# A change to a kernel

A Trainium2 kernel in raw Bass. Each change is traced through the code before it is run; then its result is given, and at the end why.

## The inputs

From the reference program:

~~~python
D_MODEL = 1024
BATCH = 1
SEQ = 1024
DEPTH = 1
PLE_DIM = 256
N_HEADS = 16
N_KV_HEADS = 2
HEAD_DIM = 64
GROUP = N_HEADS // N_KV_HEADS
ATTN_WIDTH = N_HEADS * HEAD_DIM
KV_WIDTH = N_KV_HEADS * HEAD_DIM
CONV_WIDTH = D_MODEL
CONV_KERNEL = 31
WINDOW = 128
BLOCK = 128
ROPE_DIM = HEAD_DIM // 4
ROPE_THETA = 500000.0
N_BRANCH = 2
EPS = 1e-6
MAX_POS_OFFSET = 1024
COL_SIZES = (CONV_WIDTH, CONV_WIDTH, CONV_WIDTH,
             ATTN_WIDTH, KV_WIDTH, KV_WIDTH, ATTN_WIDTH,
             D_MODEL, D_MODEL)
IN_WIDTH = sum(COL_SIZES)
kernel_name = "hybrid_conformer_conv_swa_sink_gated_merge"
_drawn_inputs = setup_inputs
def setup_inputs(seed: int = 0) -> dict:
    key = jax.random.key(seed)
    ks = jax.random.split(key, 20)
    f32 = jnp.float32
    x = jax.random.normal(ks[0], (BATCH, SEQ, D_MODEL), f32)
    p = jax.random.normal(ks[1], (DEPTH, BATCH, SEQ, PLE_DIM), f32)
    offsets = jax.random.randint(ks[2], (BATCH, 1), 0, MAX_POS_OFFSET, dtype=jnp.int32)
    positions = offsets + jnp.arange(SEQ, dtype=jnp.int32)[None, :]
    w_in = jax.random.normal(ks[3], (DEPTH, D_MODEL, IN_WIDTH), f32) * D_MODEL ** -0.5
    ln_pre = 1.0 + 0.05 * jax.random.normal(ks[4], (DEPTH, D_MODEL), f32)
    ln_post = 1.0 + 0.05 * jax.random.normal(ks[5], (DEPTH, D_MODEL), f32)
    w_dw = jax.random.normal(ks[6], (DEPTH, CONV_KERNEL, CONV_WIDTH), f32) * CONV_KERNEL ** -0.5
    b_dw = 0.02 * jax.random.normal(ks[7], (DEPTH, CONV_WIDTH), f32)
    conv_ln_g = 1.0 + 0.05 * jax.random.normal(ks[8], (DEPTH, CONV_WIDTH), f32)
    conv_ln_b = 0.02 * jax.random.normal(ks[9], (DEPTH, CONV_WIDTH), f32)
    w_pw = jax.random.normal(ks[10], (DEPTH, CONV_WIDTH, CONV_WIDTH), f32) * CONV_WIDTH ** -0.5
    sinks = 0.5 * jax.random.normal(ks[11], (DEPTH, N_HEADS), f32)
    w_br_conv = jax.random.normal(ks[12], (DEPTH, CONV_WIDTH, D_MODEL), f32) * CONV_WIDTH ** -0.5
    w_br_attn = jax.random.normal(ks[13], (DEPTH, ATTN_WIDTH, D_MODEL), f32) * ATTN_WIDTH ** -0.5
    w_out = jax.random.normal(ks[14], (DEPTH, D_MODEL, D_MODEL), f32) * D_MODEL ** -0.5
    w_ple_gate = jax.random.normal(ks[15], (DEPTH, D_MODEL, D_MODEL), f32) * D_MODEL ** -0.5
    w_ple_proj = jax.random.normal(ks[16], (DEPTH, PLE_DIM, D_MODEL), f32) * PLE_DIM ** -0.5
    return {"x": x, "p": p, "positions": positions, "w_in": w_in, "ln_pre": ln_pre,
            "ln_post": ln_post, "w_dw": w_dw, "b_dw": b_dw, "conv_ln_g": conv_ln_g,
            "conv_ln_b": conv_ln_b, "w_pw": w_pw, "sinks": sinks, "w_br_conv": w_br_conv,
            "w_br_attn": w_br_attn, "w_out": w_out, "w_ple_gate": w_ple_gate,
            "w_ple_proj": w_ple_proj}
def setup_inputs(seed=0):
    import zlib
    import numpy as np
    out = dict(_drawn_inputs(seed))
    spreads = {}
    factors = {'conv_ln_b': 4.323, 'sinks': 8.0}
    for name, (base, spread) in spreads.items():
        noise = np.random.default_rng([zlib.crc32(name.encode()), seed]).standard_normal(out[name].shape)
        drawn = base * np.exp(spread * noise) if base else spread * noise
        out[name] = __import__('jax').numpy.asarray(drawn.astype(out[name].dtype))
    for name, factor in factors.items():
        out[name] = (out[name] * factor).astype(out[name].dtype)
    return out
~~~

## The kernel

This version passes the check below. Parts that the changes do not touch are left out, as marked.

~~~python
from contextlib import ExitStack
import concourse.bass as bass
from concourse import mybir
F32 = mybir.dt.float32
F32R = mybir.dt.float32r
I32 = mybir.dt.int32
U32 = mybir.dt.uint32
ALU = mybir.AluOpType
ACT = mybir.ActivationFunctionType
AX_X = mybir.AxisListType.X
P = 128
D = 1024
S = 1024
KT = D // P
HALF = 512
PLE_KT = 2
TAPS = 31
PAD = TAPS - 1
HEADS = 16
NB = S // P
HD = 64
# ... lines 22 to 28 left out
Q0 = 34
C0 = 42
D0 = 50
E0 = 58
F0 = 66
G0 = 74
H0 = 82
I0 = 98
TILES = 114
WTILES = 98
PLE_STEPS = 2
COL = {name: 8 * j for j, name in enumerate(("ln_pre", "ln_post", "ln_g", "ln_b", "b_dw"))}
COL_TAPS = 40
COL_INV = COL_TAPS + KT * TAPS
COL_SGN = COL_INV + 1
NCOL = COL_SGN + 1
def build(nc, dram):
    with ExitStack() as ctx:
        def sem(name):
            return ctx.enter_context(nc.semaphore(name))
        KB = 1024
        start = (nc.sbuf_base + 31) // 32 * 32
        RA, RB, RC, RD, RE = (start + 32 * KB * j for j in range(5))
        W = start + 160 * KB
        G = W + 24 * KB
        def at(name, shape, dt, offset):
            return nc.alloc_sbuf_tensor_at(name, [P] + shape, dt, offset=offset)
        h_hi = at("h_hi", [KT, S], F32R, RA)
        h_lo = at("h_lo", [KT, S], F32R, RB)
        ple_out = at("ple_out", [KT, S], F32, RB)
        conv = at("conv", [KT, S], F32, RC)
        qo = at("qo", [KT, S], F32, RD)
# ... lines 61 to 68 stand in the diff
        sin_t = at("sin_t", [S], F32, RE + 16 * KB)
        rtmp = at("rtmp", [S], F32, RE + 20 * KB)
        v_t = at("v_t", [S], F32, RE + 24 * KB)
        k_raw = at("k_raw", [S], F32, RE + 28 * KB)
# ... lines 73 to 77 left out
        o_hi = at("o_hi", [KT, S], F32R, RE)
        o_lo = at("o_lo", [KT, S], F32R, RD)
        merged = at("merged", [KT, S], F32, RA)
        c_hi = at("c_hi", [KT, S], F32R, RB)
        c_lo = at("c_lo", [KT, S], F32R, RC)
# ... lines 83 to 88 left out
        x1_lo = at("x1_lo", [KT, S], F32R, RD)
        result = at("result", [KT, S], F32, RA)
        w_raw = at("w_raw", [2, KT * P], F32, W)
        w_hi = at("w_hi", [2, KT * P], F32R, W + 8 * KB)
# ... lines 93 to 98 stand in the diff
        work = at("work", [S], F32, G + 12 * KB)
        square = at("square", [HALF], F32, G + 14 * KB)
        q_blk = at("q_blk", [KT, P], F32, G + 12 * KB)
        sums = at("sums", [S], F32, G + 16 * KB)
        ident = at("ident", [P], F32, G + 20 * KB)
        ones = at("ones", [P], F32, G + 20 * KB + 512)
        upper = at("upper", [P], F32, G + 21 * KB)
        upper_q = at("upper_q", [P], F32, G + 21 * KB + 512)
        cols = at("cols", [NCOL], F32, G + 22 * KB)
# ... lines 108 to 113 left out
        half_g, half_b, mean_sq, rstd, expo = (names[n] for n in ("half_g", "half_b", "mean_sq", "rstd", "expo"))
        sinks, smax, nmax, esink, denom, rden = (names[n] for n in ("sinks", "smax", "nmax", "esink", "denom", "rden"))
        assert small <= nc.sbuf_usable_end
        psg = ctx.enter_context(nc.psum_tensor("psg", [P, 2, S], F32))
        psb = ctx.enter_context(nc.psum_tensor("psb", [P, 4, HALF], F32))
# ... lines 119 to 123 left out
        w_hi_ready = sem("w_hi_ready")
        w_lo_ready = sem("w_lo_ready")
        tile_done = sem("tile_done")
        ps_free = [sem("ps_free0"), sem("ps_free1")]
        spilled = [sem("spilled0"), sem("spilled1")]
        ple_spilled = [sem(f"ple_spilled{k}") for k in range(KT)]
        gate_loaded = [sem("gate_loaded0"), sem("gate_loaded1")]
        tanh_ready = sem("tanh_ready")
        gated = sem("gated")
        vec = sem("vec")
        pool_own = sem("pool_own")
        sq_made = sem("sq_made")
# ... lines 136 to 143 left out
        var_summed = sem("var_summed")
# ... lines 145 to 148 left out
        bcast_done = sem("bcast_done")
        full_ready = sem("full_ready")
        hi_ready = sem("hi_ready")
        lo_ready = sem("lo_ready")
        conv_done = sem("conv_done")
        csum_done = sem("csum_done")
# ... lines 155 to 158 left out
        mean_done = sem("mean_done")
        centred = sem("centred")
        qk_raw = sem("qk_raw")
        rope_done = sem("rope_done")
# ... lines 163 to 172 left out
        pt_ready = sem("pt_ready")
        pv_done = sem("pv_done")
        o_ready = sem("o_ready")
        ln_scaled = sem("ln_scaled")
        ln_tanh = sem("ln_tanh")
        ln_full = sem("ln_full")
# ... lines 179 to 183 left out
        banks01 = psb[:, 0:2, :].rearrange("p b s -> p (b s)")
        def score_banks(gp):
            return psb[:, 2 * (gp % 2):2 * (gp % 2) + 2, :].rearrange("p b (h k) -> p (b h) k", h=2)
        def col(name, k):
            return cols[:, k + COL[name]:k + COL[name] + 1]
        class Chain:
            def __init__(self, eng, s):
                self.eng, self.s, self.base, self.n = eng, s, 0, 0
            def step(self, ins):
                ins.then_inc(self.s, 1)
                self.n += 1
            def wait(self):
                self.eng.wait_ge(self.s, self.base + self.n)
            def enter(self, i, per, first=0):
                self.before, self.per = self.base + self.n, per
                self.base, self.n = (i - first) * per + self.before, 0
            def leave(self, times):
                assert self.n == self.per, (self.n, self.per)
# ... lines 202 to 207 stand in the diff
            def load_weights(step, slot, need=None):
                if need is not None:
                    sp.wait_ge(w_lo_ready, need)
                sp.dma_start(w_raw[:, slot, :], WALL[:, step, :]).then_inc(w_loaded[slot], 16)
# ... lines 212 to 214 left out
            for k in range(3):
                sp.dma_start(conv[:, k, :], XT[:, k, :]).then_inc(x_loaded[k], 16)
            load_weights(1, 1)
            for k in range(3, KT):
                sp.dma_start(conv[:, k, :], XT[:, k, :]).then_inc(x_loaded[k], 16)
# ... lines 220 to 239 left out
        def _(pe):
# ... lines 241 to 254 left out
            def first_pair():
                order = [(0, 0)] + [(slot, k - slot) for k in range(1, KT - 2) for slot in range(2)]
                order += [(0, KT - 2), (0, KT - 1)] + [(1, k) for k in range(KT - 3, KT)]
                for slot, k in order:
# ... lines 259 to 263 left out
                    for n, (w, r) in enumerate(((w_hi, h_hi), (w_lo, h_hi), (w_hi, h_lo))):
                        for h in range(2):
                            mm = nc.tensor.matmul(psg[:, slot, h * HALF:(h + 1) * HALF], w[:, slot, k * P:(k + 1) * P],
# ... lines 267 to 270 left out
            def tile(a2, j, rhs_hi, rhs_lo, ready=None, halves=(0, 1), beside=None):
                pe.wait_ge(w_lo_ready, a2 * 2 + (j + PLE_STEPS + 1))
                pe.wait_ge(ps_free[j], a2 + 4)
                product(j, rhs_hi, rhs_lo, ready, wslot=j, halves=halves, beside=beside)
            def pairs(first, last, rhs_hi, rhs_lo, ready=None, halves=(0, 1)):
                with pe.Fori(first // 2, last // 2) as i:
                    tile(i, 0, rhs_hi, rhs_lo, ready, halves)
                    tile(i, 1, rhs_hi, rhs_lo, None, halves)
            def norm_pair(first, rhs_hi, rhs_lo, ready, half, n):
# ... lines 280 to 287 left out
                tile(first // 2, 1, rhs_hi, rhs_lo, None, (half,), roots)
            def mean_square(ready, count, blocks=range(NB)):
                pe.wait_ge(ready, count)
                for c in blocks:
# ... lines 292 to 300 stand in the diff
            def p_tile_ready(k):
                pe.wait_ge(p_lo_ready, k + 1)
            pe.wait_ge(init_done, 1)
            for t in range(KT):
                if t % 4 == 0:
                    pe.wait_ge(w_lo_ready, t // 4 + 1)
                if t >= 2:
                    pe.wait_ge(ps_free[t % 2], t // 2)
                product(t % 2, p_hi, p_lo, kts=PLE_KT, wslot=t // 4, wk=(t % 4) * PLE_KT,
                        beside=p_tile_ready if t == 0 else None)
                if t == 4:
                    mean_square(sq_used, KT)
                if t == 5:
# ... lines 314 to 334 stand in the diff
                        pe.wait_ge(qk_ready, n * 2 + (3 if g or not first else 2))
                    for par in range(2):
                        if g == 1:
                            pe.wait_ge(prev_used, n * 4 + (par + 1))
                        elif not first and par == 0:
                            pe.wait_ge(pt_ready, n * 4)
                        elif not first:
                            pe.wait_ge(o_ready, n * 2)
                        for j in range(4):
# ... lines 344 to 346 left out
                            mm = nc.tensor.matmul(psb[:, 2 * par + j // 2, c + (P if first else 0):c + 2 * P],
# ... lines 348 to 350 left out
                def transposes(g):
# ... lines 352 to 356 left out
                    for gp in (2 * g, 2 * g + 1):
                        for j in range(4):
                            mm = nc.tensor.transpose(psb[:, gp % 2, j * P:(j + 1) * P], probs[:, 4 * gp + j, :], ident[:])
# ... lines 360 to 374 left out
            def attention(n, slot, c2, second=False):
                scores, _, _ = block_stages(n)
                _, last_transposes, last_outputs = block_stages(n - 1, second)
                def beside(k):
# ... lines 379 to 388 left out
            scores, _, _ = block_stages(0, True)
# ... lines 390 to 396 left out
            _, last_transposes, last_outputs = block_stages(NB - 1)
            def attention_end(k):
                if k == 2:
                    last_transposes(0)
                elif k == 4:
                    last_outputs(0)
# ... lines 403 to 414 stand in the diff
            pairs(H0, H0 + KT, m_hi, m_lo, 4 * KT, (0,))
            H1, I1 = H0 + KT, I0 + KT
            norm_pair(H1, m_hi, m_lo, None, 1, 3)
# ... lines 418 to 420 left out
            pairs(I1, TILES, x1_hi, x1_lo, 6 * KT, (1,))
        @block.gpsimd
        def _(pool):
# ... lines 424 to 487 stand in the diff
                act.nop(nofuse=True)
            def high(a2, j):
                act.wait_ge(w_loaded[j % 2], (a2 + j // 2) * 16 + 32)
                act.wait_ge(tile_done, a2 * 2 + (j + KT - 1))
                nc.scalar.activation(w_hi[:, j % 2, :], w_raw[:, j % 2, :], ACT.Copy).then_inc(w_hi_ready, 1)
            def product_done(a2, j):
                act.wait_ge(tile_done, a2 * 2 + (j + KT + 1))
            def read_out(a2, j):
                act.wait_ge(ps_free[j], a2 + 5)
            def split_high(dst, k, src, scale=1.0):
                settled()
                nc.scalar.activation(dst[:, k, :], src, ACT.Copy, scale=scale).then_inc(hi_ready, 1)
# ... lines 500 to 578 left out
            nc.scalar.activation(v_t[:], cos_t[:], ACT.Sin, scale=0.5).then_inc(sin_ready, 1)
            with act.Fori(1, KT) as i:
                glu_and_merge(i)
            product_done(K_TILE // 2, 0)
            nc.scalar.activation(k_raw[:], psg[:, 0, :], ACT.Copy).then_inc(qk_raw, 1)
            high(K_TILE // 2, 2)
# ... lines 585 to 595 stand in the diff
            query_pair(0)
            act.wait_ge(rope_done, 1)
            for g in range(2):
                for half in range(2):
                    act.dma_start(kdup[half * HD:(half + 1) * HD, g, :], k_raw[g * HD:(g + 1) * HD, :]).then_inc(k_dup, 16)
# ... lines 601 to 608 stand in the diff
            nc.scalar.activation(kblk[:, :, P:], kdup[:, :, 0:P], ACT.Copy).then_inc(qk_ready, 1)
            query_pair(KT // 2 - 1)
            act.wait_ge(rope_done, 1 + KT)
            nc.scalar.activation(q_blk[:, KT // 2:, :], qo[:, KT // 2:, 0:P], ACT.Copy).then_inc(qk_ready, 1)
            def load_qk(n):
                settled()
                nc.scalar.activation(q_blk[:], qo[:, :, bass.ds(n * P, P)], ACT.Copy).then_inc(qk_ready, 1)
                settled()
                nc.scalar.activation(kblk[:], kdup[:, :, bass.ds(n * P - P, 2 * P)], ACT.Copy).then_inc(qk_ready, 1)
# ... lines 618 to 625 left out
            def attention(n, first, last, c2, slot):
# ... lines 627 to 652 left out
                exps(3)
                product_done(c2, slot)
# ... lines 655 to 664 stand in the diff
                read_out(c2, slot)
                spill(GATES[:, n + KT, :], slot)
            c2 = C0 // 2
# ... lines 668 to 670 left out
            with act.Fori(1, NB // 2 - 1) as i:
                attention(i * 2, False, False, i + c2, 0)
                attention(i * 2 + 1, False, False, i + c2, 1)
            attention(NB - 2, False, False, c2 + NB // 2 - 1, 0)
# ... lines 675 to 709 stand in the diff
                    m = i * 2 + j
                    load_gate(m + KT, j, a2)
                    read_out(a2, j)
                    split_high(y_hi, m, work[:], 0.5)
                    high(a2, j + 2)
            with act.Fori(0, KT // 2) as i:
                a2 = i + G0 // 2
                for j in range(2):
                    m = i * 2 + j
                    load_gate(m + 2 * KT, j, a2)
                    act.wait_ge(full_ready, m + (2 * KT + 1))
                    split_high(m_hi, m, merged[:, m, :], 0.5)
                    high(a2, j + 2)
            def x_back(h, k):
                act.dma_start(ring_h[:, 0, k % 2, :], XT[:, k, h * HALF:(h + 1) * HALF]).then_inc(x_again[k % 2], 16)
            def ple_back(h, m, j):
                act.dma_start(ring_h[:, 1, j, :], PLE[:, m, h * HALF:(h + 1) * HALF]).then_inc(ple_loaded[j], 16)
            for k in range(2):
# ... lines 728 to 743 left out
            def gate_tile(a2, j, m, h, more=True, again=True):
                half = slice(h * HALF, (h + 1) * HALF)
                product_done(a2, j)
                act.wait_ge(gated, m + (h * KT + 1))
                if again:
                    ple_back(*again)
                nc.scalar.activation(tanh_h[:], psg[:, j, half], ACT.Tanh, scale=0.5).then_inc(ps_free[j], 1)
                if more:
                    high(a2, j + 2)
# ... lines 753 to 771 left out
        def _(dve):
            own = Chain(dve, vec)
# ... lines 774 to 797 stand in the diff
                if k == 0:
                    nc.vector.tensor_copy(sums[:], sq[:]).then_inc(sq_used, 1)
# ... lines 800 to 811 stand in the diff
                if k < KT:
                    stt(conv[:, k, :], conv[:, k, :], col("ln_pre", k), banks01, ALU.mult, ALU.mult).then_inc(full_ready, 1)
# ... lines 814 to 819 stand in the diff
            own.step(nc.vector.tensor_scalar(cos_t[:], v_t[:], cols[:, COL_INV:COL_INV + 1], None, ALU.mult))
            own.wait()
            own.step(nc.vector.tensor_scalar(sin_t[:], cos_t[:], 0.15915494309189535, MAGIC, ALU.mult, ALU.add))
            own.wait()
            own.step(nc.vector.tensor_scalar(sin_t[:], sin_t[:], MAGIC, None, ALU.subtract))
            for part in TWO_PI:
                own.wait()
# ... lines 827 to 851 stand in the diff
                dve.wait_ge(trig_ready, 2)
                dve.nop(nofuse=True)
                nc.vector.stream_shuffle(rtmp[:], psg[:, slot, :], swap).then_inc(ps_free[slot], 1)
                dve.wait_ge(ps_free[slot], free)
                own.step(nc.vector.tensor_tensor(rtmp[:], rtmp[:], sin_t[:], ALU.mult))
# ... lines 857 to 873 stand in the diff
                def maxima(gp):
                    hs = slice(4 * gp, 4 * gp + 4)
                    dve.wait_ge(cur_copied, n * 4 + (gp + 1))
                    if first:
                        stt(probs[:, hs, :], heads(upper_q[:], 4), NEG, probs[:, hs, :], ALU.mult, ALU.add).then_inc(prev_used, 1)
# ... lines 879 to 902 left out
                def split_window(g):
                    for gp in (2 * g, 2 * g + 1):
# ... lines 905 to 911 left out
                        own.wait()
                        nc.vector.tensor_tensor(cur, ps, prev, ALU.subtract).then_inc(pt_ready, 1)
# ... lines 914 to 917 left out
                normalise(0)
                split_window(0)
# ... lines 920 to 930 stand in the diff
                own.enter(i, 2 * 16, 1)
# ... lines 932 to 975 stand in the diff
                    m = i * 2 + j
# ... lines 977 to 982 stand in the diff
            own.step(nc.vector.memset(sums[:], 0.0))
            own.wait()
            def add_square(a2, j, m, h):
                half = slice(h * HALF, (h + 1) * HALF)
                dve.wait_ge(ps_free[j], a2 + 5)
                dve.wait_ge(sq_used, m + (h + 1) * KT)
                nc.vector.tensor_tensor(sums[:, half], sums[:, half], square[:], ALU.add).then_inc(sq_used, 1)
            def x1_full(h, k):
                half = slice(h * HALF, (h + 1) * HALF)
                dve.wait_ge(bcast_done, 3 + h)
# ... lines 993 to 1006 left out
            def gate_tile(a2, j, m, h):
                half = slice(h * HALF, (h + 1) * HALF)
                dve.wait_ge(ps_free[j], a2 + 5)
                dve.wait_ge(ple_loaded[j], (a2 - (I0 // 2 - 1)) * 16)
                dve.wait_ge(out_ready, m + (h * KT + 1))
                stt(square[:], tanh_h[:], 1.0, ring_h[:, 1, j, :], ALU.add, ALU.mult).then_inc(gated, 1)
                dve.wait_ge(gated, m + (h * KT + 2))
# ... lines 1014 to 1025 stand in the diff
            dve.sem_inc(out_ready, 1)
            for m in range(KT):
                if m == 0:
# ... lines 1029 to 1038 stand in the diff
           w_pw, sinks, w_br_conv, w_br_attn, w_out, w_ple_gate, w_ple_proj):
    import numpy as np
    import concourse.bacc as bacc
# ... lines 1042 to 1047 left out
    first = np.stack([glu, val, gconv, gattn], axis=2).reshape(P, 4 * KT, KT * P)
# ... lines 1049 to 1052 left out
    taps = np.asarray(w_dw)[0].reshape(TAPS, KT, P).transpose(2, 1, 0).reshape(P, KT * TAPS)
# ... lines 1054 to 1056 left out
    cols = np.concatenate([per_tile(a) for a in (ln_pre, ln_post, conv_ln_g, conv_ln_b, b_dw)] +
# ... lines 1058 to 1078 left out
~~~

## The check

Each version is built for the chip and then run in the instruction-level simulator with its race detector on. The run must end, and the outputs must be finite and agree with the reference within bounds. A version can fail by a data race, a semaphore race, a deadlock, NaN or inf, wrong values, a read of memory that it has not written, or a refusal by the build. The simulator fills memory that was never written with NaN and refuses most reads of bytes that still belong to an earlier tile. The race detector takes semaphore waits and drains, with what follows from them, as order. Queue order serves between TensorE's matmuls and transposes, except in the row-tile case below; on another engine it does not order a compute instruction's write after an earlier compute instruction's read, whatever the distance. It also counts as data races, when nothing orders them, two engines on one PSUM bank and 32-partition quadrant, reads included; two matmuls from different row tiles of one tiling mode into one bank and quadrant; and two Pool instructions in which different Q7 cores both read or both write the same 16 partitions, the cores being counted from each operand's start partition. A wait on an engine's compute instruction covers its earlier compute instructions. Most reads of SBUF or PSUM bytes last written under another tensor's name are refused, padding included.

## Change 1, to the kernel above

~~~diff
--- before.py
+++ after.py
@@ -61,8 +61,8 @@
         p_raw = at("p_raw", [PLE_KT, S], F32, RD)
         p_hi = at("p_hi", [PLE_KT, S], F32R, RD + 8 * KB)
         p_lo = at("p_lo", [PLE_KT, S], F32R, RD + 16 * KB)
-        u_off = RD + 24 * KB
-        u = at("u", [PAD + S], F32, u_off)
+        u_size = (4 * (PAD + S) + 31) // 32 * 32
+        u = [at(f"u{j}", [PAD + S], F32, RD + 32 * KB - u_size * (2 - j)) for j in range(2)]
         kdup = at("kdup", [2, S], F32, RE)
         vkeys = at("vkeys", [NB, P], F32, RE + 8 * KB)
         cos_t = at("cos_t", [S], F32, RE + 12 * KB)
@@ -93,6 +93,7 @@
         w_lo = at("w_lo", [2, KT * P], F32R, W + 16 * KB)
         tanh_t = at("tanh_t", [S], F32, G)
         diag = at("diag", [NB, P], F32, G)
+        diag_ln = at("diag_ln", [NB, P], F32, G + 4 * KB)
         tanh_h = at("tanh_h", [HALF], F32, G + 2 * KB)
         ring_h = at("ring_h", [2, 2, HALF], F32, G + 4 * KB)
         ring = at("ring", [2, S], F32, G + 4 * KB)
@@ -202,6 +203,8 @@
                 self.base, self.n = self.before + self.per * times, 0
         def x1_beside(m):
             return range((m - 2) * 3 // 2, min(KT, (m - 1) * 3 // 2)) if m >= 2 else ()
+        def norm_beside(m):
+            return ((0,), (1, 2), (3,), (4, 5), (6,), (7,), (), ())[m]
         block = ctx.enter_context(nc.Block())
         @block.sync
         def _(sp):
@@ -292,9 +295,9 @@
                     mm = nc.tensor.matmul(psb[:, 2, c:c + 1], sums[:, c * P:(c + 1) * P], ones[:, 0:1],
                                           start=True, stop=True)
                 mm.then_inc(msq_done, 1)
-            def broadcast(n, banks=(0, 1)):
+            def broadcast(n, banks=(0, 1), source=diag):
                 pe.wait_ge(diag_ready, n)
-                dg = diag[:].rearrange("p c q -> p (c q)")
+                dg = source[:].rearrange("p c q -> p (c q)")
                 for h, bank in enumerate(banks):
                     mm = nc.tensor.matmul(psb[:, bank, :], ones[:], dg[:, h * HALF:(h + 1) * HALF], start=True, stop=True)
                 mm.then_inc(bcast_done, 1)
@@ -314,21 +317,16 @@
                     broadcast(1)
             first_pair()
             pairs(A0 + 2, Q0, h_hi, h_lo)
-            def conv_mean_and_values(k):
+            def turn_values(k):
                 if k != 1:
                     return
-                pe.wait_ge(csum_done, KT + 1)
-                for h in range(2):
-                    mm = nc.tensor.matmul(psb[:, h, :], ones[:], sums[:, h * HALF:(h + 1) * HALF], start=True, stop=True)
-                mm.then_inc(mean_done, 1)
                 pe.wait_ge(ps_free[1], 4 + V_TILE // 2 + 1)
                 for c in range(NB):
                     mm = nc.tensor.transpose(psb[:, 2 + c // 4, (c % 4) * P:(c % 4 + 1) * P], v_t[:, c * P:(c + 1) * P], ident[:])
                 mm.then_inc(v_turned, 1)
             tile(Q0 // 2, 0, h_hi, h_lo)
-            tile(Q0 // 2, 1, h_hi, h_lo, beside=conv_mean_and_values)
+            tile(Q0 // 2, 1, h_hi, h_lo, beside=turn_values)
             pairs(Q0 + 2, C0, h_hi, h_lo)
-            pe.wait_ge(centred, KT)
             def block_stages(n, first=False):
                 def scores(g):
                     if g == 0 or first:
@@ -403,12 +401,20 @@
                     last_transposes(1)
                 elif k == 6:
                     last_outputs(1)
-                elif k == 7:
-                    pe.wait_ge(o_ready, 2 * NB)
-                    mean_square(var_summed, KT + 1)
+            def conv_mean(k):
+                if k != 1:
+                    return
+                pe.wait_ge(csum_done, KT + 1)
+                pe.wait_ge(pt_ready, 4 * NB)
+                pe.wait_ge(o_ready, 2 * NB)
+                for h in range(2):
+                    mm = nc.tensor.matmul(psb[:, h, :], ones[:], sums[:, h * HALF:(h + 1) * HALF], start=True, stop=True)
+                mm.then_inc(mean_done, 1)
             tile(D0 // 2, 0, h_hi, h_lo, beside=attention_end)
-            tile(D0 // 2, 1, h_hi, h_lo, beside=lambda k: broadcast(2) if k == 4 else None)
-            pairs(D0 + 2, E0, h_hi, h_lo)
+            tile(D0 // 2, 1, h_hi, h_lo, beside=conv_mean)
+            pairs(D0 + 2, D0 + 6, h_hi, h_lo)
+            tile(D0 // 2 + 3, 0, h_hi, h_lo, beside=lambda k: mean_square(var_summed, KT + 1) if k == 1 else None)
+            tile(D0 // 2 + 3, 1, h_hi, h_lo, beside=lambda k: broadcast(2, source=diag_ln) if k == 1 else None)
             pairs(E0, F0, o_hi, o_lo, KT)
             pairs(F0, G0, c_hi, c_lo, 2 * KT)
             pairs(G0, H0, y_hi, y_lo, 3 * KT)
@@ -424,64 +430,22 @@
             own = Chain(pool, pool_own)
             nc.gpsimd.memset(ones[:], 1.0).then_inc(init_done, 1)
             own.step(nc.gpsimd.memset(expo[:], -0.5))
-            def low_part(step, slot):
-                pool.wait_ge(w_hi_ready, step + 1)
-                nc.gpsimd.tensor_tensor(w_lo[:, slot, :], w_raw[:, slot, :], w_hi[:, slot, :].bitcast(F32),
-                                        ALU.subtract).then_inc(w_lo_ready, 1)
-            def low(a2, j):
-                low_part(a2 * 2 + (PLE_STEPS + j), j % 2)
             def rsqrt(n, c=slice(0, NB)):
                 pool.wait_ge(msq_ready, n)
                 own.wait()
                 nc.gpsimd.tensor_tensor(rstd[:, c], mean_sq[:, c], expo[:, c], ALU.pow).then_inc(rstd_ready, 1)
-            def add_conv(i):
-                pool.wait_ge(conv_done, i + 2)
-                pool.wait_ge(csum_done, i + 1)
-                nc.gpsimd.tensor_tensor(sums[:], sums[:], conv[:, i, :], ALU.add).then_inc(csum_done, 1)
-            pool.wait_ge(w_lo_ready, 1)
-            low_part(1, 1)
             rsqrt(1)
             nc.gpsimd.memset(sums[:], 0.0).then_inc(csum_done, 1)
-            for j in range(6):
-                low(0, j)
             pool.wait_ge(sin_ready, 1)
             own.step(nc.gpsimd.tensor_tensor(cos_t[:], v_t[:], v_t[:], ALU.mult))
             own.wait()
             nc.gpsimd.tensor_scalar(cos_t[:], cos_t[:], -2.0, 1.0, ALU.mult, ALU.add).then_inc(trig_ready, 1)
             nc.gpsimd.tensor_scalar(sin_t[:], sin_t[:], cols[:, COL_SGN:COL_SGN + 1], None, ALU.mult).then_inc(trig_ready, 1)
-            with pool.Fori(1, KT) as i:
-                low(i * 2, 2)
-                add_conv(i - 1)
-                low(i * 2, 3)
-                low(i * 2, 4)
-                low(i * 2, 5)
-            low(Q0 // 2, 0)
-            add_conv(KT - 1)
-            low(Q0 // 2, 1)
             pool.wait_ge(mean_done, 1)
             nc.gpsimd.memset(sums[:], 0.0).then_inc(var_summed, 1)
-            pool.wait_ge(spilled[1], 16 * 8)
-            with pool.Fori(0, KT // 2) as i:
-                low(i + Q0 // 2 + 1, 0)
-                low(i + Q0 // 2 + 1, 1)
-                for j in range(2):
-                    c = i * 2 + j
-                    pool.wait_ge(centred, c + 1)
-                    pool.wait_ge(var_summed, c + 1)
-                    nc.gpsimd.tensor_tensor(ring[:, 1, :], conv[:, c, :], conv[:, c, :], ALU.mult).then_inc(sq_made, 1)
-                    pool.wait_ge(sq_made, c + 1)
-                    nc.gpsimd.tensor_tensor(sums[:], sums[:], ring[:, 1, :], ALU.add).then_inc(var_summed, 1)
-            def lows(first, last):
-                with pool.Fori(first // 2, last // 2) as i:
-                    low(i, 0)
-                    low(i, 1)
-            lows(Q0 + 10, D0 + 2)
             rsqrt(2)
-            lows(D0 + 2, H0 + KT + 2)
             rsqrt(3, slice(0, NB // 2))
-            lows(H0 + KT + 2, I0 + 2)
             rsqrt(4, slice(NB // 2, NB))
-            lows(I0 + 2, TILES)
         @block.scalar
         def _(act):
             def settled():
@@ -585,11 +549,11 @@
             product_done(K_TILE // 2, 1)
             act.wait_ge(trig_ready, 1)
             nc.scalar.activation(v_t[:], psg[:, 1, :], ACT.Copy).then_inc(ps_free[1], 1)
-            def query_pair(i):
+            def query_pair(i, conv_over=False):
                 for j in range(2):
                     high(i + Q0 // 2, j + 1)
                     product_done(i + Q0 // 2, j)
-                    if j == 0:
+                    if conv_over:
                         act.wait_ge(conv_done, KT + 1)
                     settled()
                     nc.scalar.activation(qo[:, i * 2 + j, :], psg[:, j, :], ACT.Copy).then_inc(qk_raw, 1)
@@ -601,8 +565,8 @@
             act.wait_ge(v_turned, 1)
             nc.scalar.activation(vkeys[:].rearrange("p c d -> p (c d)"), psb[:, 2:4, :].rearrange("p b s -> p (b s)"),
                                  ACT.Copy).then_inc(v_ready, 1)
-            with act.Fori(1, KT // 2 - 1) as i:
-                query_pair(i)
+            query_pair(1)
+            query_pair(2, True)
             act.wait_ge(rope_done, 1 + KT // 2)
             act.wait_ge(k_dup, 64)
             nc.scalar.activation(q_blk[:, 0:KT // 2, :], qo[:, 0:KT // 2, 0:P], ACT.Copy).then_inc(qk_ready, 1)
@@ -655,10 +619,10 @@
                 if not first:
                     act.wait_ge(ps_free[1 - slot], c2 + 4 + slot)
                 nc.scalar.activation(tanh_t[:], psg[:, slot, :], ACT.Tanh, scale=0.5).then_inc(tanh_ready, 1)
+                high(c2, slot + 2)
                 if not last:
                     load_qk(n + 1)
                 outputs(0)
-                high(c2, slot + 2)
                 outputs(1)
                 if not last:
                     load_v(n + 1)
@@ -675,35 +639,47 @@
             attention(NB - 1, False, True, c2 + NB // 2 - 1, 1)
             act.wait_ge(spilled[0], 16 * 12)
             act.wait_ge(spilled[1], 16 * 12)
-            with act.Fori(0, KT // 2) as i:
-                a2 = i + D0 // 2
-                for j in range(2):
-                    m = i * 2 + j
-                    product_done(a2, j)
-                    act.wait_ge(full_ready, m + KT)
-                    act.wait_ge(bcast_done, 2)
-                    nc.scalar.activation(tanh_t[:], psg[:, j, :], ACT.Tanh, scale=0.5).then_inc(tanh_ready, 1)
-                    high(a2, j + 2)
-                    act.wait_ge(full_ready, m + (KT + 1))
-                    split_high(o_hi, m, qo[:, m, :], 0.5)
-                    act.wait_ge(ln_scaled, m + 1)
-                    act.wait_ge(ln_full, m + 1 if j == 0 else m)
-                    settled()
-                    nc.scalar.activation(ring[:, j, :], conv[:, m, :], ACT.Tanh, bias=half_b[:, bass.ds(m, 1)],
-                                         scale=half_g[:, bass.ds(m, 1)]).then_inc(ln_tanh, 1)
-            act.wait_ge(ln_full, KT + 1)
+            def square_conv(c):
+                act.wait_ge(centred, c + 1)
+                if c >= 2:
+                    act.wait_ge(var_summed, c)
+                nc.scalar.activation(ring[:, c % 2, :], conv[:, c, :], ACT.Square).then_inc(sq_made, 1)
+            for m in range(KT):
+                a2, j = (D0 + m) // 2, m % 2
+                product_done(a2, j)
+                act.wait_ge(full_ready, m + KT)
+                nc.scalar.activation(tanh_t[:], psg[:, j, :], ACT.Tanh, scale=0.5).then_inc(tanh_ready, 1)
+                high(a2, j + 2)
+                act.wait_ge(full_ready, m + (KT + 1))
+                split_high(o_hi, m, qo[:, m, :], 0.5)
+                if m < KT // 2:
+                    square_conv(2 * m)
+                    square_conv(2 * m + 1)
             def load_gate(r, slot, a2):
                 act.wait_ge(ps_free[slot], a2 + 4)
                 act.dma_start(ring[:, slot, :], GATES[:, r, :]).then_inc(gate_loaded[slot], 16)
-            with act.Fori(0, KT // 2) as i:
-                a2 = i + E0 // 2
-                for j in range(2):
-                    m = i * 2 + j
-                    load_gate(m, j, a2)
-                    if j == 0:
-                        act.wait_ge(tile_done, E0 + KT)
-                    split_high(c_hi, m, conv[:, m, :], 0.5)
-                    high(a2, j + 2)
+            def norm_tanh(k):
+                act.wait_ge(ln_scaled, k + 1)
+                if k >= 2:
+                    act.wait_ge(ln_full, k - 1)
+                nc.scalar.activation((tanh_t, work)[k % 2][:], conv[:, k, :], ACT.Tanh, bias=half_b[:, k:k + 1],
+                                     scale=half_g[:, k:k + 1]).then_inc(ln_tanh, 1)
+            def c_high(k):
+                act.wait_ge(ln_full, k + 1)
+                split_high(c_hi, k, conv[:, k, :], 0.5)
+            act.wait_ge(bcast_done, 2)
+            for m in range(KT):
+                a2, j = (E0 + m) // 2, m % 2
+                load_gate(m, j, a2)
+                if m == 0:
+                    act.wait_ge(tile_done, E0 + KT)
+                for k in norm_beside(m):
+                    norm_tanh(k)
+                    if k > 0:
+                        c_high(k - 1)
+                high(a2, j + 2)
+                if m == KT - 1:
+                    c_high(KT - 1)
             with act.Fori(0, KT // 2) as i:
                 a2 = i + F0 // 2
                 for j in range(2):
@@ -774,24 +750,30 @@
             stt = nc.vector.scalar_tensor_tensor
             def product_done(a2, j):
                 dve.wait_ge(tile_done, a2 * 2 + (j + KT + 1))
+            def low(step, slot):
+                dve.wait_ge(w_hi_ready, step + 1)
+                nc.vector.tensor_tensor(w_lo[:, slot, :], w_raw[:, slot, :], w_hi[:, slot, :].bitcast(F32),
+                                        ALU.subtract).then_inc(w_lo_ready, 1)
+            def tile_low(t):
+                low(t + PLE_STEPS, t % 2)
             def split_low(dst, hi, k, src, count, scale=1.0):
                 dve.wait_ge(hi_ready, count)
                 stt(dst[:, k, :], src, scale, hi[:, k, :].bitcast(F32), ALU.mult, ALU.subtract).then_inc(lo_ready, 1)
             def variance(n, c=slice(0, NB)):
                 dve.wait_ge(msq_done, n)
                 nc.vector.tensor_scalar(mean_sq[:, c], psb[:, 2, c], 1.0 / D, EPS, ALU.mult, ALU.add).then_inc(msq_ready, 1)
-            def diagonal(n, c=slice(0, NB)):
+            def diagonal(n, c=slice(0, NB), into=diag):
                 k = c.stop - c.start
                 dve.wait_ge(rstd_ready, n)
-                nc.vector.tensor_tensor(diag[:, 0:k, :], ident[:].rearrange("p (a q) -> p a q", a=1).to_broadcast([P, k, P]),
+                nc.vector.tensor_tensor(into[:, 0:k, :], ident[:].rearrange("p (a q) -> p a q", a=1).to_broadcast([P, k, P]),
                                         rstd[:, c].rearrange("p (c a) -> p c a", a=1).to_broadcast([P, k, P]),
                                         ALU.mult).then_inc(diag_ready, 1)
-            dve.wait_ge(w_hi_ready, 1)
-            nc.vector.tensor_tensor(w_lo[:, 0, :], w_raw[:, 0, :], w_hi[:, 0, :].bitcast(F32), ALU.subtract).then_inc(w_lo_ready, 1)
+            low(0, 0)
             for k in range(PLE_KT):
                 dve.wait_ge(p_hi_ready, k + 1)
                 nc.vector.tensor_tensor(p_lo[:, k, :], p_raw[:, k, :], p_hi[:, k, :].bitcast(F32), ALU.subtract).then_inc(p_lo_ready, 1)
-            nc.vector.memset(u[:, 0:PAD], 0.0).then_inc(conv_done, 1)
+            nc.vector.memset(u[0][:, 0:PAD], 0.0)
+            nc.vector.memset(u[1][:, 0:PAD], 0.0).then_inc(conv_done, 1)
             for k in range(KT):
                 dve.wait_ge(sq_ready, k + 1)
                 sq = (tanh_t, work)[k % 2]
@@ -800,12 +782,15 @@
                 else:
                     dve.wait_ge(sq_used, k)
                     nc.vector.tensor_tensor(sums[:], sums[:], sq[:], ALU.add).then_inc(sq_used, 1)
+                if k == 3:
+                    low(1, 1)
             dve.wait_ge(consts_loaded, 16 * 5)
             taps = cols[:, COL_TAPS:COL_TAPS + KT * TAPS]
             own.step(nc.vector.tensor_scalar(taps, taps, 0.5, None, ALU.mult))
             own.step(nc.vector.tensor_scalar(half_g[:], cols[:, COL["ln_g"]:COL["ln_g"] + KT], 0.5, None, ALU.mult))
             own.step(nc.vector.tensor_scalar(half_b[:], cols[:, COL["ln_b"]:COL["ln_b"] + KT], 0.5, None, ALU.mult))
             variance(1)
+            tile_low(0)
             diagonal(1)
             dve.wait_ge(bcast_done, 1)
             for k in range(KT + 1):
@@ -814,6 +799,8 @@
                 if k > 0:
                     dve.wait_ge(ple_spilled[k - 1], 16)
                     split_low(h_lo, h_hi, k - 1, conv[:, k - 1, :], k)
+                if k == 2:
+                    tile_low(1)
             dve.wait_ge(pos_loaded, 16)
             own.step(nc.vector.tensor_copy(v_t[:], k_raw[:].bitcast(I32)))
             own.wait()
@@ -827,25 +814,49 @@
                 own.step(stt(cos_t[:], sin_t[:], -part, cos_t[:], ALU.mult, ALU.add))
             own.wait()
             nc.vector.tensor_scalar(cos_t[:], cos_t[:], 3.1415925, -3.1415925, ALU.min, ALU.max).then_inc(ang_ready, 1)
-            with dve.Fori(0, KT) as i:
-                own.enter(i, TAPS)
+            tile_low(2)
+            def conv_input(i):
                 product_done(i * 2, 1)
                 dve.wait_ge(ps_free[0], i * 2 + 5)
-                dve.wait_ge(conv_done, i + 1)
-                stt(u[:, PAD:], tanh_t[:], 1.0, psg[:, 1, :], ALU.add, ALU.mult).then_inc(ps_free[1], 1)
-                dve.wait_ge(ps_free[1], i * 2 + 5)
-                def tap(j):
-                    return cols[:, bass.ds(i * TAPS + (COL_TAPS + j), 1)]
-                acc = conv[:, i, :]
-                own.step(nc.vector.tensor_scalar(acc, u[:, 0:S], tap(0), cols[:, bass.ds(i + COL["b_dw"], 1)], ALU.mult, ALU.add))
-                own.step(nc.vector.tensor_scalar(work[:], u[:, 1:1 + S], tap(1), None, ALU.mult))
-                for j in range(2, TAPS):
-                    dst = (acc, work[:])[j % 2]
-                    dve.wait_ge(vec, own.base + own.n - 1)
-                    own.step(stt(dst, u[:, j:j + S], tap(j), dst, ALU.mult, ALU.add))
-                own.wait()
-                nc.vector.tensor_tensor(acc, acc, work[:], ALU.add).then_inc(conv_done, 1)
-            own.leave(KT)
+                if i >= 2:
+                    dve.wait_ge(conv_done, i)
+                stt(u[i % 2][:, PAD:], tanh_t[:], 1.0, psg[:, 1, :], ALU.add, ALU.mult).then_inc(ps_free[1], 1)
+            def add_to_mean(i):
+                dve.wait_ge(conv_done, i + 2)
+                dve.wait_ge(csum_done, i + 1)
+                nc.vector.tensor_tensor(sums[:], sums[:], conv[:, i, :], ALU.add).then_inc(csum_done, 1)
+            def conv_steps():
+                for i in range(KT):
+                    def tap(j):
+                        return cols[:, COL_TAPS + i * TAPS + j:COL_TAPS + i * TAPS + j + 1]
+                    acc, src = conv[:, i, :], u[i % 2]
+                    dve.wait_ge(ps_free[1], i * 2 + 5)
+                    own.step(nc.vector.tensor_scalar(acc, src[:, 0:S], tap(0), col("b_dw", i), ALU.mult, ALU.add))
+                    yield
+                    if i > 0:
+                        add_to_mean(i - 1)
+                        yield
+                    dve.wait_ge(conv_done, i + 1)
+                    own.step(nc.vector.tensor_scalar(work[:], src[:, 1:1 + S], tap(1), None, ALU.mult))
+                    yield
+                    for j in range(2, TAPS):
+                        dst = (acc, work[:])[j % 2]
+                        dve.wait_ge(vec, own.base + own.n - 1)
+                        own.step(stt(dst, src[:, j:j + S], tap(j), dst, ALU.mult, ALU.add))
+                        yield
+                    own.wait()
+                    nc.vector.tensor_tensor(acc, acc, work[:], ALU.add).then_inc(conv_done, 1)
+                    yield
+                add_to_mean(KT - 1)
+            steps = conv_steps()
+            def taps(n):
+                for _ in range(n):
+                    next(steps, None)
+            for t in range(2, Q0 - 1):
+                if t % 4 == 2:
+                    conv_input(t // 4)
+                tile_low(t + 1)
+                taps(7 if t % 2 == 0 else 8)
             swap = [p ^ 8 if p < 16 else p for p in range(32)]
             def rope(t, slot, count, free):
                 dve.wait_ge(qk_raw, count)
@@ -857,17 +868,14 @@
                 own.step(nc.vector.tensor_tensor(t, t, cos_t[:], ALU.mult))
                 own.wait()
                 nc.vector.tensor_tensor(t, t, rtmp[:], ALU.add).then_inc(rope_done, 1)
+            tile_low(Q0)
+            taps(4)
             rope(k_raw[:], 0, 1, K_TILE // 2 + 5)
-            with dve.Fori(0, KT // 2) as i:
-                own.enter(i, 4)
-                dve.wait_ge(mean_done, 1)
-                for j in range(2):
-                    c = i * 2 + j
-                    stt(conv[:, c, :], banks01, -1.0 / D, conv[:, c, :], ALU.mult, ALU.add).then_inc(centred, 1)
-                for j in range(2):
-                    dve.wait_ge(rope_done, i * 2 + (j + 1))
-                    rope(qo[:, i * 2 + j, :], j, i * 2 + (j + 2), i + (Q0 // 2 + 5))
-            own.leave(KT // 2)
+            for j in range(KT):
+                tile_low(Q0 + 1 + j)
+                taps(5 if j < 5 else 40)
+                dve.wait_ge(rope_done, j + 1)
+                rope(qo[:, j, :], j % 2, j + 2, (Q0 + j) // 2 + 5)
             def heads(ap, n):
                 return ap.rearrange("p (a q) -> p a q", a=1).to_broadcast([P, n, P])
             def attention(n, first, c2, slot):
@@ -920,11 +928,11 @@
                 normalise(1)
                 dve.wait_ge(tanh_ready, n + 1)
                 dve.wait_ge(spilled[slot], (c2 - C0 // 2) * 16 + 16 * 8)
-                if slot == 1:
-                    dve.wait_ge(var_summed, KT + 1)
                 stt(ring[:, slot, :], tanh_t[:], 1.0, psg[:, slot, :], ALU.add, ALU.mult).then_inc(ps_free[slot], 1)
+                low(c2 * 2 + (slot + 2 + PLE_STEPS), slot)
                 split_window(1)
             c2 = C0 // 2
+            tile_low(C0 + 1)
             attention(0, True, c2, 0)
             attention(1, False, c2, 1)
             with dve.Fori(1, NB // 2) as i:
@@ -932,44 +940,67 @@
                 attention(i * 2, False, i + c2, 0)
                 attention(i * 2 + 1, False, i + c2, 1)
             own.leave(NB // 2 - 1)
+            def centre(c):
+                dve.wait_ge(mean_done, 1)
+                stt(conv[:, c, :], banks01, -1.0 / D, conv[:, c, :], ALU.mult, ALU.add).then_inc(centred, 1)
+            def add_to_variance(c):
+                dve.wait_ge(sq_made, c + 1)
+                dve.wait_ge(var_summed, c + 1)
+                nc.vector.tensor_tensor(sums[:], sums[:], ring[:, c % 2, :], ALU.add).then_inc(var_summed, 1)
             own.wait()
-            dve.sem_inc(ln_full, 1)
-            variance(2)
-            dve.wait_ge(ps_free[1], D0 // 2 + 4)
-            diagonal(2)
-            dve.wait_ge(bcast_done, 2)
-            with dve.Fori(0, KT // 2) as i:
-                own.enter(i, 2)
-                a2 = i + D0 // 2
-                for j in range(2):
-                    m = i * 2 + j
-                    dve.wait_ge(tanh_ready, m + (KT + 1))
-                    stt(work[:], tanh_t[:], 1.0, psg[:, j, :], ALU.add, ALU.mult).then_inc(ps_free[j], 1)
-                    dve.wait_ge(ps_free[j], i + (D0 // 2 + 5))
-                    nc.vector.tensor_tensor(qo[:, m, :], qo[:, m, :], work[:], ALU.mult).then_inc(full_ready, 1)
-                    nc.vector.tensor_tensor(conv[:, m, :], conv[:, m, :], banks01, ALU.mult).then_inc(ln_scaled, 1)
-                    split_low(o_lo, o_hi, m, qo[:, m, :], m + (KT + 1), 0.5)
-                    dve.wait_ge(ln_tanh, m + 1)
-                    own.step(nc.vector.tensor_scalar(conv[:, m, :], conv[:, m, :], cols[:, bass.ds(m + COL["ln_g"], 1)],
-                                                     cols[:, bass.ds(m + COL["ln_b"], 1)], ALU.mult, ALU.add))
-                    own.wait()
-                    stt(conv[:, m, :], ring[:, j, :], 1.0, conv[:, m, :], ALU.add, ALU.mult).then_inc(ln_full, 1)
-            own.leave(KT // 2)
+            for m in range(KT):
+                a2, j = (D0 + m) // 2, m % 2
+                if m == 6:
+                    variance(2)
+                dve.wait_ge(tanh_ready, m + (KT + 1))
+                stt(work[:], tanh_t[:], 1.0, psg[:, j, :], ALU.add, ALU.mult).then_inc(ps_free[j], 1)
+                tile_low(D0 + m + 2)
+                dve.wait_ge(ps_free[j], a2 + 5)
+                nc.vector.tensor_tensor(qo[:, m, :], qo[:, m, :], work[:], ALU.mult).then_inc(full_ready, 1)
+                if m < KT // 2:
+                    centre(2 * m)
+                    centre(2 * m + 1)
+                split_low(o_lo, o_hi, m, qo[:, m, :], m + (KT + 1), 0.5)
+                if m < KT // 2:
+                    add_to_variance(2 * m)
+                    add_to_variance(2 * m + 1)
+                if m == 6:
+                    diagonal(2, into=diag_ln)
+            def norm_scale(k):
+                dve.wait_ge(bcast_done, 2)
+                nc.vector.tensor_tensor(conv[:, k, :], conv[:, k, :], banks01, ALU.mult).then_inc(ln_scaled, 1)
+            def norm_finish(k):
+                dve.wait_ge(ln_tanh, k + 1)
+                own.step(nc.vector.tensor_scalar(conv[:, k, :], conv[:, k, :], col("ln_g", k), col("ln_b", k), ALU.mult, ALU.add))
+                own.wait()
+                stt(conv[:, k, :], (tanh_t, work)[k % 2][:], 1.0, conv[:, k, :], ALU.add, ALU.mult).then_inc(ln_full, 1)
+            def c_low(k):
+                split_low(c_lo, c_hi, k, conv[:, k, :], k + (2 * KT + 1), 0.5)
             def gate(a2, j, r):
                 product_done(a2, j)
                 dve.wait_ge(gate_loaded[j], r * 16)
-            with dve.Fori(0, KT // 2) as i:
-                for j in range(2):
-                    m = i * 2 + j
-                    split_low(c_lo, c_hi, m, conv[:, m, :], m + (2 * KT + 1), 0.5)
-                    gate(i + E0 // 2, j, i + 1)
-                    stt(merged[:, m, :], ring[:, j, :], 1.0, psg[:, j, :], ALU.add, ALU.mult).then_inc(ps_free[j], 1)
+            for m in range(KT):
+                a2, j = (E0 + m) // 2, m % 2
+                for k in norm_beside(m):
+                    norm_scale(k)
+                    if k > 0:
+                        norm_finish(k - 1)
+                    if k > 1:
+                        c_low(k - 2)
+                if m == 6:
+                    norm_finish(KT - 1)
+                    c_low(KT - 2)
+                gate(a2, j, m // 2 + 1)
+                stt(merged[:, m, :], ring[:, j, :], 1.0, psg[:, j, :], ALU.add, ALU.mult).then_inc(ps_free[j], 1)
+                tile_low(E0 + m + 2)
+            c_low(KT - 1)
             with dve.Fori(0, KT // 2) as i:
                 for j in range(2):
                     m = i * 2 + j
                     gate(i + F0 // 2, j, i + 5)
                     dve.wait_ge(lo_ready, m + 3 * KT)
                     nc.vector.tensor_tensor(work[:], psg[:, j, :], ring[:, j, :], ALU.mult).then_inc(ps_free[j], 1)
+                    low(i * 2 + (j + F0 + 2 + PLE_STEPS), j)
                     split_low(y_lo, y_hi, m, work[:], m + (3 * KT + 1), 0.5)
             with dve.Fori(0, KT // 2) as i:
                 for j in range(2):
@@ -977,6 +1008,7 @@
                     gate(i + G0 // 2, j, i + 9)
                     dve.wait_ge(full_ready, m + 2 * KT)
                     stt(work[:], ring[:, j, :], 1.0, psg[:, j, :], ALU.add, ALU.mult).then_inc(ps_free[j], 1)
+                    low(i * 2 + (j + G0 + 2 + PLE_STEPS), j)
                     dve.wait_ge(ps_free[j], i + (G0 // 2 + 5))
                     nc.vector.tensor_tensor(merged[:, m, :], merged[:, m, :], work[:], ALU.add).then_inc(full_ready, 1)
                     split_low(m_lo, m_hi, m, merged[:, m, :], m + (4 * KT + 1), 0.5)
@@ -1014,12 +1046,14 @@
                 stt(result[:, m, half], square[:], 0.5, wout[:, m, half], ALU.mult, ALU.add).then_inc(out_ready, 1)
             with dve.Fori(0, KT // 2) as i:
                 for j in range(2):
+                    low(i * 2 + (j + H0 + 2 + PLE_STEPS), j)
                     add_square(i + H0 // 2, j, i * 2 + j, 0)
             for m in range(KT):
                 if m == 0:
                     variance(3, slice(0, NB // 2))
                     diagonal(3, slice(0, NB // 2))
                 some_x1(0, m)
+                tile_low(H0 + KT + m + 2)
                 add_square((H0 + KT + m) // 2, m % 2, m, 1)
             dve.wait_ge(sq_used, 3 * KT)
             dve.sem_inc(gated, 1)
@@ -1029,10 +1063,12 @@
                     variance(4, slice(NB // 2, NB))
                     diagonal(4, slice(NB // 2, NB))
                 some_x1(1, m)
+                tile_low(I0 + m + 2)
                 gate_tile((I0 + m) // 2, m % 2, m, 0)
-            with dve.Fori(0, KT // 2) as i:
-                for j in range(2):
-                    gate_tile(i + (I0 + KT) // 2, j, i * 2 + j, 1)
+            for m in range(KT):
+                if m < KT - 2:
+                    tile_low(I0 + KT + m + 2)
+                gate_tile((I0 + KT + m) // 2, m % 2, m, 1)
 SHAPES = {"xT": [P, KT, S], "pT": [P, PLE_KT, S], "weights": [P, PLE_STEPS + WTILES, KT * P], "cols": [P, NCOL],
           "masks": [P, 3, P], "positions": [P, S], "sinks_b": [P, HEADS]}
 def kernel(x, p, positions, w_in, ln_pre, ln_post, w_dw, b_dw, conv_ln_g, conv_ln_b,
~~~

### Trace

1. Hunks in order.
- `u` becomes two buffers at the top of RD. `diag_ln` is added at G+4 KB. `norm_beside` is added.
- PE: `broadcast` takes a source. The mean moves from the Q tiles to D tile 1. The sum of squares and broadcast 2 move to D tiles 6 and 7. The wait `centred >= KT` goes.
- Pool: loses all weight splits, the conv sums and the variance sums.
- Act: `query_pair` takes `conv_over`. The D and E loops are unrolled. It now squares conv, and its norm tanh moves to the E loop.
- DVE: takes `low`, `conv_steps`, centring, variance adds and the norm pieces, with new semaphore counts.

2. `u` addresses. `u_size = (4 * (PAD + S) + 31) // 32 * 32`: 4*1054 = 4216, rounded to 4224. For j=0 the offset is RD + 32768 - 8448 = RD + 24320. For j=1 it is RD + 28544, ending at RD + 32768.
The old `u` began at RD + 24576. `p_lo` is `at("p_lo", [PLE_KT, S], F32R, RD + 16 * KB)`: 8192 bytes from RD+16384 to RD+24576. Thus u0 columns 0..63 share 256 bytes per partition with `p_lo[:, 1, 960:1024]`.

3. Question: is `p_lo` dead when u0 is first written? DVE order is `low(0, 0)`, then the two `p_lo` subtracts with `.then_inc(p_lo_ready, 1)`, then immediately `nc.vector.memset(u[0][:, 0:PAD], 0.0)`. The memset writes bytes RD+24320..24439, which are `p_lo[:, 1, 960:990]`. No wait stands before it.
PE reads `p_lo` as rhs in `product(t % 2, p_hi, p_lo, kts=PLE_KT, ...)` for t=0..7. At t=0 it waits `init_done`, `w_lo_ready >= 1` (from `low(0, 0)`, before the memset) and `p_lo_ready >= k + 1`, at most 2, also incremented before the memset.
The inside of `product` is partly unseen, but its arguments include `p_lo`, and the semaphores offered to t=0 are these. Nothing orders the memset against that read. If PE reads first, the write follows unordered; if the memset runs first, PE reads zeros owned by `u0`. The two engines are independent processors, synchronised only by semaphores, as the Trainium skill's architecture overview says. This is an unordered conflict on SBUF in every schedule.

4. What would a later tile see? At t=4 PE waits `w_lo_ready >= 2`, from `low(1, 1)` after the memset on DVE. So that read is ordered and finds bytes last written under `u0`: a refused read, but later than t=0. At t=0 the refusal also arises if the memset lands before the `p_lo` matmul.

5. The other end of `u`: qo tile 5 spans 20..24 KB and now overlaps u0, tile 6 overlaps both, and tile 7 overlaps u1. `query_pair(2, True)` waits `conv_done >= KT + 1` before writing qo 4 and 5. The write is protected, but does DVE reach that count?

6. Steps of `conv_steps`. For i=0: tap 0, tap 1, 29 taps, final add = 32 yields. For i>0 there is one more for `add_to_mean`: 33. In total 32 + 7*33 = 263, and the 263rd `next` issues the last add, raising `conv_done` to 9.
The loop `for t in range(2, Q0 - 1)` covers t=2..32: 16 even trips at 7 = 112 and 15 odd at 8 = 120, giving 232. `taps(4)` gives 236. Then `taps(5 if j < 5 else 40)` for j=0..4 gives 241, 246, 251, 256, 261.
At j=4 only 261 are issued, so `conv_done` is 8. Next is `rope(qo[:, 4, :], 0, 6, ...)`, which waits `qk_raw >= 6`. `qk_raw` holds 1 for K and 4 for qo 0..3, so 5. The sixth comes from Act in `query_pair(2, True)` at j=0, which first waits `conv_done >= 9`. DVE waits for Act and Act for DVE: a certain hang, far later than step 3.

7. Does a conv input come in time? u parity i=7 is written at t=30, after 14*7 + 14*8 = 210 steps; i=7 starts at step 231. The wait `conv_done >= i` before reuse of u[i%2] needs tile i-2 complete: at i=2, t=10, 60 steps are issued and tile 0 needs 32. This closes.

8. `diag_ln` occupies G+4..8 KB, the first `ring` slot. Act's last square into slot 0 is c=6. DVE adds it at m=3, long before `diagonal(2, into=diag_ln)` at m=6, whose rstd depends on `var_summed >= KT + 1` through PE, DVE and Pool. `load_gate(0, ...)` into slot 0 follows `bcast_done >= 2`. Closed.

9. PSUM banks 0 and 1 for the mean: `conv_mean` waits `pt_ready >= 4 * NB` and `o_ready >= 2 * NB`, and broadcast 2 waits for `rstd`, which follows all eight centrings by way of `sq_made` and `var_summed`. Closed by those waits.

10. `norm_beside` lists 0, (1,2), 3, (4,5), 6, 7. Act's `c_high(6)` comes at m=5 after `norm_tanh(7)` and needs `ln_full >= 7`, which DVE gives at m=5. DVE's `norm_finish(7)` at m=6 needs `ln_tanh >= 8`, already issued. No cycle.

11. Pool losing its work leaves the memsets, the `rsqrt` calls and the trig steps, which wait only on other engines and on Pool's own earlier steps. The new DVE `low` operands are all SBUF and legal.

12. Weighing: the memset of u0 over `p_lo` is met first, near the start of the run, and is unordered on every schedule. The same bytes may instead be reported as a read under another name, and the hang at the fifth Q rope lies behind both. The forecast is a data race between the DVE memset and the PE read of `p_lo`.

Verdict before the run: it fails with a data race (chance of passing: 3 in 100).

### Result

The version read memory that it had not written, or went out of bounds.

~~~text
RuntimeError: Attempt to read data for sbuf tensor p_lo_56 (id: 13) accessed memory that's potentially conflicting with
  - u0_57 (line 55, 
~~~

## Why change 1 failed

Another version passed the same check. Against the failing version:

~~~diff
--- before.py
+++ after.py
@@ -685,17 +685,17 @@
                 for j in range(2):
                     m = i * 2 + j
                     load_gate(m + KT, j, a2)
+                    high(a2, j + 2)
                     read_out(a2, j)
                     split_high(y_hi, m, work[:], 0.5)
-                    high(a2, j + 2)
             with act.Fori(0, KT // 2) as i:
                 a2 = i + G0 // 2
                 for j in range(2):
                     m = i * 2 + j
                     load_gate(m + 2 * KT, j, a2)
+                    high(a2, j + 2)
                     act.wait_ge(full_ready, m + (2 * KT + 1))
                     split_high(m_hi, m, merged[:, m, :], 0.5)
-                    high(a2, j + 2)
             def x_back(h, k):
                 act.dma_start(ring_h[:, 0, k % 2, :], XT[:, k, h * HALF:(h + 1) * HALF]).then_inc(x_again[k % 2], 16)
             def ple_back(h, m, j):
@@ -772,8 +772,6 @@
             for k in range(PLE_KT):
                 dve.wait_ge(p_hi_ready, k + 1)
                 nc.vector.tensor_tensor(p_lo[:, k, :], p_raw[:, k, :], p_hi[:, k, :].bitcast(F32), ALU.subtract).then_inc(p_lo_ready, 1)
-            nc.vector.memset(u[0][:, 0:PAD], 0.0)
-            nc.vector.memset(u[1][:, 0:PAD], 0.0).then_inc(conv_done, 1)
             for k in range(KT):
                 dve.wait_ge(sq_ready, k + 1)
                 sq = (tanh_t, work)[k % 2]
@@ -815,6 +813,9 @@
             own.wait()
             nc.vector.tensor_scalar(cos_t[:], cos_t[:], 3.1415925, -3.1415925, ALU.min, ALU.max).then_inc(ang_ready, 1)
             tile_low(2)
+            dve.wait_ge(tile_done, KT)
+            nc.vector.memset(u[0][:, 0:PAD], 0.0)
+            nc.vector.memset(u[1][:, 0:PAD], 0.0).then_inc(conv_done, 1)
             def conv_input(i):
                 product_done(i * 2, 1)
                 dve.wait_ge(ps_free[0], i * 2 + 5)
@@ -873,7 +874,7 @@
             rope(k_raw[:], 0, 1, K_TILE // 2 + 5)
             for j in range(KT):
                 tile_low(Q0 + 1 + j)
-                taps(5 if j < 5 else 40)
+                taps(5 if j < 4 else 40)
                 dve.wait_ge(rope_done, j + 1)
                 rope(qo[:, j, :], j % 2, j + 2, (Q0 + j) // 2 + 5)
             def heads(ap, n):
~~~

The message reports a read of `p_lo` over bytes that now belong to `u0`. With `u_size` = 4224, `u[0]` starts at RD + 32768 - 8448 = RD + 24320, while `p_lo` runs from RD + 16384 to RD + 24576. The overlap is 256 bytes per partition, `p_lo[:, 1, 960:1024]`. Right after the two `p_lo` subtracts, DVE issues `nc.vector.memset(u[0][:, 0:PAD], 0.0)`: 120 bytes over columns 960 to 989, with no wait for PE. PE reads `p_lo` in all eight PLE tiles. From t=4 each read is certainly after the memset, because `w_lo_ready >= 2` comes from `low(1, 1)`, later on DVE. The refused read is likely an earlier one; the printed part does not name it.

The message's rule, matching the stated check, decides: most reads of bytes last written under another name are refused, this one included. In the original kernel, `u_off = RD + 24 * KB` began exactly where `p_lo` ends.

The repair moves both memsets behind `dve.wait_ge(tile_done, KT)`, that is, until the eight PLE tiles are done. The overlap stays, but `p_lo` is dead by then: a cure. A chip would be harmed too: by the code, the memset zeroes low parts that later matmuls still need, though how large the output error would be was not run.

The trace in hindsight. Step 12 went wrong. Steps 2 to 4 found the right lines and bytes, and step 4 even says the t=4 read "finds bytes last written under `u0`: a refused read". Step 12 then put the race first because it is "unordered on every schedule". It assumed without checking that the race report would precede the refusal. The refusal is just as certain: `low(1, 1)` stands after the memset, so t=4 must read overwritten bytes. It likely comes early as well, since the 30-column memset is DVE's next instruction after the second `p_lo` subtract, which PE itself awaits through `p_lo_ready`. The race at t=0 is also real by the printed waits, but was not what the run reported.

The second fault, step 6, recounts correctly: 236 + 5*5 = 261 of 263 steps, `conv_done` 8 against 9, `qk_raw` 5 against 6. That hang was not run. The passing version does not have it: `taps(5 if j < 4 else 40)` finishes the convolution before the rope at j=4.

The trace missed a third fault, because step 11 checked only the operands of the new DVE `low` calls and not what they wait for. In the G loop DVE runs `low(i * 2 + (j + G0 + 2 + PLE_STEPS), j)` before it raises `full_ready`, and that `low` waits for the `w_hi_ready` of Act's `high(a2, j + 2)`. Act reaches that `high` only after `act.wait_ge(full_ready, m + (2 * KT + 1))`, so by the printed waits each engine waits for the other at m=0. This hang was not run either; the passing version puts `high(a2, j + 2)` before that wait.

To carry over. When a buffer is moved so that it overlaps an older one, find the older buffer's last reader and check that the new buffer's first write, even a small padding memset, waits for it. If some read must follow that write, forecast a refused read as well as any race.
